# A change to a kernel

A Trainium2 kernel in raw Bass. Each change is traced through the code before it is run; then its result is given, and at the end why.

## The inputs

From the reference program:

~~~python
D_MODEL = 1024
BATCH = 1
SEQ = 256
DEPTH = 1
CHUNK = 64
D_MIX = D_MODEL
N_GROUPS = 4
GROUP_W = D_MIX // N_GROUPS
HEAD_DIM = 64
FOX_HEADS = GROUP_W // HEAD_DIM
FOX_DH = HEAD_DIM
Q_BLOCK = 128
FOX_BIAS_INIT = 2.0
GDN_HEADS = GROUP_W // HEAD_DIM
GDN_DK = HEAD_DIM
GDN_DV = HEAD_DIM
GDN_CONV = 4
HG_HEADS = GROUP_W // HEAD_DIM
HG_DK = HEAD_DIM
HG_DV = HEAD_DIM
HG_KW = HG_HEADS * HG_DK
GLA_HEADS = GROUP_W // HEAD_DIM
GLA_DV = HEAD_DIM
GLA_DK = HEAD_DIM // 2
GLA_KW = GLA_HEADS * GLA_DK
GLA_RANK = 16
GLA_NORM = 16.0
LA_BLOCK = 16
D_FF = ((8 * D_MODEL // 3 + 255) // 256) * 256
FFN_CONV = 3
EPS = 1e-6
IN_SIZES = (
    3 * GROUP_W, FOX_HEADS,
    3 * GROUP_W, GDN_HEADS, GDN_HEADS, GROUP_W,
    HG_KW, HG_KW, GROUP_W, GROUP_W,
    2 * GLA_KW, GROUP_W, GLA_RANK, GROUP_W,
)
IN_COLS = sum(IN_SIZES)
DEPTH_2 = 2
N_A_LAYERS = DEPTH_2 // 2
N_B_LAYERS = DEPTH_2 - N_A_LAYERS
CONV_WIDTH = 3
N_HEADS = 8
HEAD_DIM_2 = D_MODEL // (2 * N_HEADS)
def setup_inputs(seed=0):
    out = dict(first_inputs(seed))
    for name, value in second_inputs(seed + 1).items():
        if name != "x":
            out[name + "_2"] = value
    return out
def setup_inputs(seed=0):
    import zlib
    import numpy as np
    out = dict(_drawn_inputs(seed))
    spreads = {}
    factors = {'fox_b_f': 67.952, 'gla_b_gk': 3.324, 'ffn_conv_b': 2.87, 'g_pre_ple_2': 4.64}
    for name, (base, spread) in spreads.items():
        noise = np.random.default_rng([zlib.crc32(name.encode()), seed]).standard_normal(out[name].shape)
        drawn = base * np.exp(spread * noise) if base else spread * noise
        out[name] = jnp.asarray(drawn.astype(out[name].dtype))
    for name, factor in factors.items():
        out[name] = (out[name] * factor).astype(out[name].dtype)
    return out
~~~

## The kernel

This version passes the check below. Parts that the changes do not touch are left out, as marked.

~~~python
import math
from contextlib import ExitStack
import numpy as np
import concourse.bass as bass
from concourse import mybir
F = mybir.dt.float32
R = mybir.dt.float32r
I32 = mybir.dt.int32
ALU = mybir.AluOpType
ACT = mybir.ActivationFunctionType
AX = mybir.AxisListType.X
P = 128
TOK = 256
# ... lines 14 to 44 left out
MASKS = ("e1", "e2", "e4", "e8", "e16", "e32", "e64", "after", "tri", "ones", "tri_again",
# ... lines 46 to 64 left out
T_PARTS = 5
# ... lines 66 to 91 left out
def build(nc, weights, small_in, x_in, masks_in, ident_in, channel_in, row_in, w_gk_in, p_in, table_in,
          onehot_in, flip_in, last_gain_in, out):
    bias_dram = nc.dram_tensor("bias_by_distance", (N_HEADS, N_DIST), F, kind="Internal").ap()
    with ExitStack() as ctx:
        sems = {}
        def sem(name):
            if name not in sems:
                sems[name] = ctx.enter_context(nc.semaphore(name))
            return sems[name]
# ... lines 101 to 118 left out
        ones = sb("ones", [P, P])
# ... lines 120 to 125 left out
        arena_store = sb("arena", [P, ARENA])
        arena = {"at": 0, "n": 0}
# ... lines 128 to 201 left out
        sq4 = xn.rearrange("p t n -> p (t n)").rearrange("p (b n) -> p b n", b=4)
# ... lines 203 to 227 left out
        sum_y = place([P, 512])
# ... lines 229 to 302 left out
        def y_square(q, i):
            return sum(SQUARES_OF_POST[:q]) + i
        def y_sum(q, i=1):
            return sum(SUMS_OF_POST[:q]) + i
# ... lines 307 to 313 left out
        def _(sp):
# ... lines 315 to 322 left out
            for half, done in enumerate((sem("half_loaded"), raw_loaded[2])):
                part = slice(half * BLK // 2, (half + 1) * BLK // 2)
                sp.dma_start(raw[:, 2, part], weights[1][:, part]).then_inc(done, 16)
# ... lines 326 to 350 left out
        def _(pool):
            own, count = sem("pool_own"), [0]
            def link(ins):
                count[0] += 1
                ins.then_inc(own, 1)
                pool.wait_ge(own, count[0])
            pool.memset(eps[:, :], EPS).then_inc(once("eps_set")[0], 1)
            pool.memset(ones[:, :], 1.0).then_inc(once("ones_set")[0], 1)
# ... lines 359 to 361 left out
            link(pool.memset(table, NEG))
# ... lines 363 to 375 left out
        def _(pe):
# ... lines 377 to 415 left out
                last.then_inc(block_used, 1)
            def add(o, lhs, rhs, start=False, stop=False):
                return pe.matmul(o, lhs, rhs, start=start, stop=stop, skip_group_check=True)
            def columns_by_chunk(p, n0, banks, operand):
                a_hi, a_lo = operand
                for k in range(KC):
                    for lo in range(2):
                        pe.wait_ge(lo_chunk if lo else hi_chunk, chunk_at(p, k))
                        for j, bank in enumerate(banks):
                            slot = (n0 + j) % RING
                            if k == 0 and lo == 0:
                                block_ready(n0 + j)
                            for f in range(2):
                                at = k * 256 + f * P
                                o = PS[:, bank, f * TOK:(f + 1) * TOK]
                                if lo:
                                    last = add(o, w_hi[:, slot, at:at + P], a_lo[:, k, :], False, k == KC - 1)
                                    if k == KC - 1 and f == 1:
                                        last.then_inc(block_used, 1)
                                else:
                                    add(o, w_hi[:, slot, at:at + P], a_hi[:, k, :], k == 0 and f == 0)
                                    add(o, w_lo[:, slot, at:at + P], a_hi[:, k, :])
            def columns_by_part(n0, bank, low_last, middle, chunks=None):
                slot = n0 % RING
                def part(w, lo, first=False, last=False):
                    for f in range(2):
                        o = PS[:, bank, f * TOK:(f + 1) * TOK]
                        for k in range(KC):
                            if chunks is not None and f == 0:
                                pe.wait_ge(lo_chunk if lo else hi_chunk, chunks + k)
                            at = k * 256 + f * P
                            ins = add(o, w[:, slot, at:at + P], h_lo[:, k, :] if lo else h_hi[:, k, :],
                                      first and f == 0 and k == 0, last and k == KC - 1)
                    return ins
                pe.wait_ge(hi_ready, n0 + 1)
                part(w_hi, False, first=True)
                if low_last:
                    pe.wait_ge(lo_ready, n0 + 1)
                    part(w_lo, False)
                    middle()
                    part(w_hi, True, last=True).then_inc(block_used, 1)
                else:
                    part(w_hi, True)
                    middle()
                    pe.wait_ge(lo_ready, n0 + 1)
                    part(w_lo, False, last=True).then_inc(block_used, 1)
            def channel_rows(n0, slot, operand, k0, first, final, bank_of=lambda c: c // 2, signal=True, at_chunk=None,
                             order=range(KC), signals=(1, 3, 5)):
                block_ready(n0)
                a_hi, a_lo = operand
                for c in order:
                    if at_chunk:
                        at_chunk(c)
                    o = PS[:, bank_of(c), (c % 2) * TOK:(c % 2 + 1) * TOK]
                    for kk in range(2):
                        at = kk * D + c * P
                        ws_hi, ws_lo = w_hi[:, slot, at:at + P], w_lo[:, slot, at:at + P]
                        add(o, ws_hi, a_hi[:, k0 + kk, :], first and kk == 0 and c % 2 == 0)
                        add(o, ws_hi, a_lo[:, k0 + kk, :])
                        last = add(o, ws_lo, a_hi[:, k0 + kk, :], False, final and kk == 1)
                    if final and signal and c in signals:
                        last.then_inc(bank_summed, 1)
                last.then_inc(block_used, 1)
            def last_rows(n, operand, q):
                def other_half(c):
                    if c in (5, 7):
                        pe.wait_ge(sem("y_squares"), y_square(q, 4 if c == 5 else 3))
                channel_rows(n, n % RING, operand, 6, False, True, at_chunk=other_half, order=LAST_ORDER,
                             signals=(1, 3, 6, 4, 5))
            def keep_busy(n, bank):
                for _ in range(n):
                    add(PS[:, bank, :], zeros_r[:, 0:P], zeros_r[:, :], True, True)
            def mean_of_x(p, bank, total, by_token=False):
                if p == 0:
                    pe.wait_ge(*once("zeros"))
                pe.wait_ge(sem("x_sum"), p + 1)
                last = add(PS[:, bank, 0:TOK], ones[:, :], total[:, 0:TOK], True, True)
                if by_token:
                    for t in range(TT):
                        last = add(PS[:, bank, TOK + 2 * t:TOK + 2 * t + 2], total[:, t * P:(t + 1) * P], ones[:, 0:2], False, True)
# ... lines 496 to 508 stand in the diff
                pe.wait_ge(sem("y_squares"), y_square(q, 5))
                add(o, ones[:, :], sq4[:, 3, TOK:512], False, True).then_inc(sem("y_ms"), 1)
            def mean_of_products(q):
                pe.wait_ge(sem("x_rstd"), 5)
                o = PS[:, 7, 0:TOK]
                chunk = lambda c: sq4[:, c // 2, (c % 2) * TOK:(c % 2 + 1) * TOK]
                for c in range(KC):
                    pe.wait_ge(sem("y_squares"), y_square(q, c // 2 + 1 if c < 6 else c - 2))
                    last = add(o, ones[:, :], chunk(c), c == 0, c == KC - 1)
                last.then_inc(sem("y_ms"), 1)
            def last_layer(p, q):
                def token_major(slot, operand, k0, b, bank, first, final, high=True, low=True):
                    t, half = divmod(b, 2)
                    tok = slice(t * P, (t + 1) * P)
                    o = PS[:, bank, :]
                    for kk in range(2):
                        at = slice(kk * D + half * 512, kk * D + (half + 1) * 512)
                        hi, lo = (a[:, k0 + kk, tok] for a in operand)
                        if high:
                            add(o, hi, w_hi[:, slot, at], first and kk == 0)
                            last = add(o, lo, w_hi[:, slot, at])
                        if low:
                            last = add(o, hi, w_lo[:, slot, at], False, final and kk == 1)
                    return last
                n = STEP["ple_proj1"]
                block_ready(n)
                for b in range(4):
                    if b == 3:
                        pe.wait_ge(sem("y_rstd"), q + 1)
                    last = token_major(n % RING, (p_hi, p_lo), 0, b, 4 + b, True, True)
                last.then_inc(block_used, 1)
                n = STEP["ple_gate1"]
                gate = lambda j, b: token_major((n + j) % RING, operand_of(p + 1), 2 * j, b, b, j == 0, j == 3)
                for j in range(2):
                    pe.wait_ge(hi_chunk, chunk_at(p + 1, 2 * j + 1))
                    pe.wait_ge(lo_chunk, chunk_at(p + 1, 2 * j + 1))
                    block_ready(n + j)
                    for b in range(4):
                        if j == 0:
                            pe.wait_ge(sem("y_scaled"), T_PARTS * q + 2 + b)
                        last = gate(j, b)
                    last.then_inc(block_used, 1)
                def mean_by_token():
                    pe.wait_ge(sem("x_sum"), p + 2)
                    pe.wait_ge(sem("proj_copied"), 2)
                    for t in range(TT):
                        last = add(PS[:, 4, 2 * t:2 * t + 2], sum_x[:, t * P:(t + 1) * P], ones[:, 0:2], t == 0, True)
                    last.then_inc(sem("x_ms"), 1)
                def turn_x(b):
                    t, half = divmod(b, 2)
                    for c in range(4):
                        last = pe.transpose(PS[:, 4 + b, c * P:(c + 1) * P], x[:, 4 * half + c, t * P:(t + 1) * P], ident[:, :])
                    last.then_inc(sem("mixed_turned"), 1)
                for k in (2 * 2 + 1, KC - 1):
                    pe.wait_ge(hi_chunk, chunk_at(p + 1, k))
                    pe.wait_ge(lo_chunk, chunk_at(p + 1, k))
                pe.wait_ge(hi_ready, n + 3)
                for b in range(2):
                    token_major((n + 2) % RING, operand_of(p + 1), 4, b, b, False, False, low=False)
                pe.wait_ge(lo_ready, n + 3)
                for b in range(2):
                    token_major((n + 2) % RING, operand_of(p + 1), 4, b, b, False, False, high=False)
                mean_by_token()
                block_ready(n + 3)
                gate(3, 0).then_inc(bank_summed, 1)
                gate(3, 1).then_inc(bank_summed, 1)
                pe.wait_ge(sem("x_rstd"), p + 2)
                pe.wait_ge(sem("proj_copied"), 5)
                for b in range(4):
                    turn_x(b)
                gate(2, 2)
                gate(3, 2).then_inc(bank_summed, 1)
                gate(2, 3)
                gate(3, 3).then_inc(bank_summed, 1)
            def turn_mixed(banks):
                for t in range(TT):
                    for j in [2 * b + j for b in banks for j in range(2)]:
                        at = (j % 2) * TOK + t * P
                        last = pe.transpose(PS[:, 4 + j // 2, at:at + P], xn[:, t, j * P:(j + 1) * P], ident[:, :])
                        if t == TT - 1 and j % 2:
# ... lines 589 to 1108 left out
            def heads_mean(j):
# ... lines 1110 to 1112 left out
                mm(PS[:, mean_bank[j], :], ones[:, :], sq4[:, j, :]).then_inc(sem("head_ms"), 1)
# ... lines 1114 to 1154 left out
        def _(act):
# ... lines 1156 to 1159 left out
            def link(ins):
                mark(ins)
                act.wait_ge(own, count[0])
# ... lines 1163 to 1170 left out
            def prepare(p):
                hi = operand_of(p)[0]
                for b in range(4):
# ... lines 1174 to 1179 left out
                    act.activation(sq4[:, b, :], flat(x[:, 2 * b:2 * b + 2, :]), ACT.Square).then_inc(sem("x_squares"), 1)
            def first_chunks():
                for b in range(4):
# ... lines 1183 to 1193 left out
                    act.activation(sq4[:, b, :], flat(x[:, 2 * b:2 * b + 2, :]), ACT.Square).then_inc(sem("x_squares"), 1)
# ... lines 1195 to 1213 left out
            def squares_of_y(u, q, n_used):
                def square(b, half=slice(0, 512)):
                    act.activation(sq4[:, b, half], PS[:, b, half], ACT.Square).then_inc(sem("y_squares"), 1)
# ... lines 1217 to 1233 left out
            def rstd_y(q):
                act.wait_ge(sem("y_ms"), q + 1)
                link(act.activation(r_y, PS[:, 7, 0:TOK], ACT.Ln, scale=1.0 / D, bias=eps[:, :]))
# ... lines 1237 to 1263 left out
            def gates():
# ... lines 1265 to 1271 left out
                link(act.activation(gate_l, gate_z, ACT.Abs))
                link(act.activation(gate_l, gate_l, ACT.Exp, scale=-1.0))
# ... lines 1274 to 1288 left out
            def log_sigmoid(dst, k):
                s = sq[:, (k - 1) * 512:(k - 1) * 512 + dst.shape[1] * dst.shape[2]].rearrange("p (t n) -> p t n", t=TT)
                link(act.activation(s, dst, ACT.Abs))
                link(act.activation(s, s, ACT.Exp, scale=-1.0))
# ... lines 1293 to 1309 left out
            def rstd16(ready, done, scale, n=16):
                act.wait_ge(*once(ready))
                s = stat[:, 8:8 + n]
                link(act.activation(s, s, ACT.Ln, scale=scale, bias=eps[:, :]))
                act.activation(s, s, ACT.Exp, scale=-0.5).then_inc(once(done)[0], 1)
# ... lines 1315 to 1352 left out
            def heads_rstd(k):
                act.wait_ge(sem("group_sums"), k + 1)
                s = stat[:, 8:24]
                link(act.activation(s, s, ACT.Ln, scale=1.0 / DH, bias=eps[:, :]))
# ... lines 1357 to 1597 left out
            def ffn_and_ple(layer, p, q):
# ... lines 1599 to 1621 left out
                done = sem("gate_sigmoid")
                z = (s_gate, hidden, y_gate, y_up)
                for part in range(5):
                    act.wait_ge(sem("ple_z"), 5 * layer + part + 1)
                    v = flat(z[part]) if part < 3 else z[3][:, part - 3, :]
                    act.activation(v, v, ACT.Sigmoid).then_inc(done, 1)
# ... lines 1628 to 1634 left out
            def last_products(q):
# ... lines 1636 to 1640 left out
                def square(b):
                    act.wait_ge(sem("ple_product"), 5 + b + 1)
                    act.activation(sq4[:, b, :], by_quarter[:, b, :], ACT.Square, accum_out=sum_of_squares[:, b:b + 1]) \
                        .then_inc(sem("y_squares"), 1)
                def rstd(t):
                    act.wait_ge(sem("y_squares"), y_square(q, 2 * t + 2))
                    act.wait_ge(sem("y_sum"), y_sum(q, t + 1))
                    r = norm_r[:, t:t + 1]
                    link(act.activation(r, sum_of_squares[:, 2 * t + 1:2 * t + 2], ACT.Ln, scale=1.0 / D, bias=norm_bias[:, t:t + 1]))
# ... lines 1650 to 1662 left out
            def product_squares(layer, q, part):
                act.wait_ge(sem("ple_product"), 5 * layer + part + 1)
                at, n = (512 * part, 512) if part < 3 else (1536 + 256 * (part - 3), 256)
                act.activation(sq4.rearrange("p b n -> p (b n)")[:, at:at + n], flat(prod)[:, at:at + n], ACT.Square) \
                    .then_inc(sem("y_squares"), 1)
# ... lines 1668 to 1694 left out
            def head_squares(j):
                act.wait_ge(sem("heads_out"), j + 1)
                act.activation(sq4[:, j, :], PS[:, (2, 2, 5, 4)[j], :], ACT.Square).then_inc(sem("head_squares"), 1)
            def head_rstd(j):
                act.wait_ge(sem("head_ms"), j + 1)
                s = sq4[:, j, :]
                link(act.activation(s, PS[:, (3, 3, 6, 7)[j], :], ACT.Ln, scale=1.0 / P, bias=eps[:, :]))
# ... lines 1702 to 1766 left out
        def _(dve):
            own, count = sem("dve_own"), [0]
# ... lines 1769 to 1773 left out
            def link(ins):
                mark(ins)
                settle()
# ... lines 1777 to 1792 left out
            def sum_of_x(p, dst):
                dve.wait_ge(sem("x_squares"), 4 * p + 2)
                link(tt(dst, sq4[:, 0, :], sq4[:, 1, :], ALU.add))
                dve.wait_ge(sem("x_squares"), 4 * p + 3)
                link(tt(dst, dst, sq4[:, 2, :], ALU.add))
                dve.wait_ge(sem("x_squares"), 4 * p + 4)
                mark(tt(dst, dst, sq4[:, 3, :], ALU.add))
# ... lines 1800 to 1832 left out
            def sigmoid_rest(v):
                link(ts(v, v, 1.0, None, ALU.add))
# ... lines 1835 to 1864 left out
            def gk_logs():
# ... lines 1866 to 1868 left out
                link(stt(la[:, :, 2, :], la[:, :, 2, :], 0.0, s, ALU.min, ALU.subtract))
# ... lines 1870 to 1902 left out
            def gdn_norms():
                dve.wait_ge(*once("gdn_rstd"))
                link(ts(stat[:, 8:16], stat[:, 8:16], DH ** -0.5, None, ALU.mult))
# ... lines 1906 to 1932 left out
            def gdn_first_inverse():
                dve.wait_ge(sem("m_ready"), 1)
                dve.wait_ge(*once("decay_turned"))
                link(tt(inv, m_gd, units(packed(6), 8), ALU.mult))
                tt(inv, units(packed(-1), 8), inv, ALU.subtract).then_inc(sem("inv_ready"), 1)
            def gdn_first_turned():
# ... lines 1939 to 1942 left out
                link(tt(inv_t, mt_gd, units(packed(0), 8), ALU.mult))
# ... lines 1944 to 1983 left out
            def fox_and_gdn_norm():
# ... lines 1985 to 1987 left out
                link(tt(v, v, s, ALU.mult))
# ... lines 1989 to 2030 left out
            def fox_scale():
                dve.wait_ge(*once("fox_rstd"))
                st = stat[:, 8:24].rearrange("p (t s h) -> p t s h", t=TT, s=2)
                link(ts(st[:, :, 0, :], st[:, :, 0, :], DH ** -0.5, None, ALU.mult))
# ... lines 2035 to 2043 left out
            def fox_out(r):
                dve.wait_ge(sem("fox_probs"), 4 * (r + 1))
                sums = stat[:, 32:40].rearrange("p (t h) -> p t h", t=TT)[:, :, 2 * r:2 * r + 2]
                link(dve.reciprocal(sums, sums))
# ... lines 2048 to 2054 left out
            def la_keys():
# ... lines 2056 to 2059 left out
                link(stt(z, z, 0.0, s, ALU.max, ALU.add))
# ... lines 2061 to 2206 left out
                    dve.wait_ge(bank_summed, bank_sum(u, c // 2 + 1))
                else:
                    dve.wait_ge(block_used, n_used)
            def add_residual(u, n_used):
                def update(c):
                    chunk_done(u, c, n_used)
                    tt(x[:, c, :], x[:, c, :], PS[:, c // 2, (c % 2) * TOK:(c % 2 + 1) * TOK], ALU.add).then_inc(x_chunk, 1)
                update(0)
                update(1)
                chunk_lo(u + 1, 0)
                update(2)
                update(3)
                chunk_lo(u + 1, 1)
                ahead(n_used - 1)
                chunk_lo(u + 1, 2)
                update(4)
                update(5)
                chunk_lo(u + 1, 3)
                update(6)
                update(7)
                for c in range(4, KC):
                    chunk_lo(u + 1, c)
                sum_of_x(u + 1, sum_x)
            def add_post(u, q, y, banks_first=False, between=None):
                scaled, done = sem("y_scaled"), [T_PARTS * q]
                dve.wait_ge(sem("y_rstd"), q + 1)
                def scale(b, half=None):
                    if half is None:
                        tt(y_scaled[b], y(b), units(r_y, 2), ALU.mult).then_inc(scaled, 1)
                    else:
                        tt(y_scaled[b][:, half, :], y(b)[:, half, :], r_y, ALU.mult).then_inc(scaled, 1)
                def update(c):
                    dve.wait_ge(scaled, T_PARTS * q + (c + 1 if c < 2 else c // 2 + 2))
                    stt(x[:, c, :], y_scaled[c // 2][:, c % 2, :], ch("post", KC * q + c), x[:, c, :], ALU.mult, ALU.add) \
                        .then_inc(x_chunk, 1)
                lo = (lambda c: chunk_lo(u + 1, c)) if u < 7 else (lambda c: None)
                scale(0, 0)
                if u + 1 in (3, 5, 6):
                    dve.wait_ge(scaled, T_PARTS * q + 1)
                    hi = operand_of(u + 1)[0]
                    stt(hi[:, 0, :], y_scaled[0][:, 0, :], first_gain, first_x, ALU.mult, ALU.add).then_inc(hi_chunk, 1)
                update(0)
                scale(0, 1)
                if not banks_first:
                    dve.wait_ge(x_chunk, KC * u + 1)
                    lo(0)
                update(1)
                scale(1)
                if banks_first:
                    scale(2)
                    lo(0)
                lo(1) if banks_first else update(2)
                scale(3) if banks_first else lo(1)
                if banks_first:
                    update(2)
                update(3)
                if between is not None:
                    ahead(between)
                if not banks_first:
                    scale(2)
                lo(2)
                if banks_first:
                    lo(3)
                update(4)
                if not banks_first:
                    lo(3)
                update(5)
                if not banks_first:
                    scale(3)
                lo(4)
                update(6)
                lo(5)
                update(7)
                lo(6)
                lo(7)
                if u < 7:
                    sum_of_x(u + 1, sum_x)
            def sum_of_y(q):
                done = sem("y_sum")
                if q in (0, 3):
# ... lines 2287 to 2299 stand in the diff
                dve.wait_ge(sem("y_squares"), y_square(q, 3))
                tt(sum_y, sum_y, sq4[:, 2, :], ALU.add).then_inc(done, 1)
            add_residual(0, STEP["mix_out"] + 4)
            def older_taps(y, src, col, ready):
                for c in range(2):
                    stt(y[:, c, 1:TOK], src[:, c, 0:TOK - 1], channel[:, bass.ds(col(1) + c, 1)], y[:, c, 1:TOK],
                        ALU.mult, ALU.add).then_inc(ready[0], 1)
                dve.wait_ge(ready[0], ready[1])
                for c in range(2):
                    ins = stt(y[:, c, 2:TOK], src[:, c, 0:TOK - 2], channel[:, bass.ds(col(0) + c, 1)], y[:, c, 2:TOK],
                              ALU.mult, ALU.add)
                return ins
            def ffn(f, p):
                n0 = STEP[f"ffn{f}"]
                conv = PC[f"ffn_conv{f}"]
                def split_of(n_base, step, i):
                    split(n_base + step * i, n_base % RING)
                def read(z, bank, done, q, n_used):
                    dve.wait_ge(block_used, n_used)
                    tt(z, pair(bank), units(r_x[:, 0:TOK], 2), ALU.mult).then_inc(done, 1)
                    dve.wait_ge(done, q + (PAIRS * f + 1))
                def read_wide(z, bank, done, q, n_used, copied):
                    dve.wait_ge(block_used, n_used)
                    dve.wait_ge(sem("low_copied"), copied)
                    tt(z, PS[:, bank:bank + 2, 0:TOK], low, ALU.add).then_inc(sem("parts_added"), 1)
                    dve.wait_ge(sem("parts_added"), copied)
                    tt(z, z, units(r_x[:, 0:TOK], 2), ALU.mult).then_inc(done, 1)
                    dve.wait_ge(done, q + (PAIRS * f + 1))
                def gate(q):
                    dve.wait_ge(sem("gate_last_tap"), q + (PAIRS * f + 1))
                    older_taps(y_gate, z_gate, lambda tap: 2 * q + (conv + tap * 2 * FT),
                               (sem("first_taps"), 4 * q + (4 * PAIRS * f + 2))).then_inc(sem("gate_convolved"), 1)
                def up(q):
                    dve.wait_ge(sem("up_last_tap"), q + (PAIRS * f + 1))
                    older_taps(y_up, z_up, lambda tap: 2 * q + (conv + tap * 2 * FT + FT),
                               (sem("first_taps"), 4 * q + (4 * PAIRS * f + 4))).then_inc(sem("up_convolved"), 1)
                    dve.wait_ge(sem("up_convolved"), q + (PAIRS * f + 1))
                    dve.wait_ge(sem("gate_silu"), q + (PAIRS * f + 1))
                    tt(hidden, s_gate, y_up, ALU.mult).then_inc(sem("hidden_ready"), 1)
                def hid_part(q, odd):
                    dve.wait_ge(sem("hidden_hi"), q + (PAIRS * f + 1))
                    tt(hid[odd][1], hidden, hid[odd][0].bitcast(F), ALU.subtract).then_inc(sem("hidden_split"), 1)
                def triple(q, n_base, step, i, odd):
                    read_wide(z_gate, 4, sem("gate_read"), q, n_base + 1 + step * i, 2 * q + (low_base(f) - 4))
                    split_of(n_base + 3, step, i)
                    gate(q)
                    read_wide(z_up, 6, sem("up_read"), q, n_base + 2 + step * i, 2 * q + (low_base(f) - 3))
                    split_of(n_base + 4, step, i)
                    up(q)
                    split_of(n_base + 5, step, i)
                    hid_part(q, odd)
                ahead(n0)
                fold_sum(sum_x)
                ahead(n0 + 1)
                dve.wait_ge(sem("x_rstd"), p + 1)
                read(z_gate, 4, sem("gate_read"), 0, n0 + 1)
                ahead(n0 + 2)
                gate(0)
                read(z_up, 5, sem("up_read"), 0, n0 + 2)
                ahead(n0 + 3)
                up(0)
                read(z_gate, 6, sem("gate_read"), 1, n0 + 3)
                ahead(n0 + 4)
                hid_part(0, 0)
                gate(1)
                read(z_up, 7, sem("up_read"), 1, n0 + 4)
                ahead(n0 + 5)
                up(1)
                read_wide(z_gate, 4, sem("gate_read"), 2, n0 + 5, low_base(f) + 1)
                hid_part(1, 1)
                if f:
                    dve.wait_ge(sem("p_hi"), f)
                    tt(p_lo, p_tok, p_hi.bitcast(F), ALU.subtract).then_inc(sem("p_split"), 1)
                gate(2)
                ahead(n0 + 6)
                read(z_up, 6, sem("up_read"), 2, n0 + 6)
                up(2)
                ahead(n0 + 7)
                hid_part(2, 0)
                with dve.Fori(1, 5) as i:
# ... lines 2380 to 2389 left out
            for i in range(4):
# ... lines 2391 to 2419 left out
                if i == 0:
                    link(tt(z_gate, pair(SC_BANKS[0][2]), units(r_x[:, 0:TOK], 2), ALU.mult))
                else:
                    add_parts(z_gate, SC_BANKS[i][2], n + 3, WIDE + 3 * i)
                    link(tt(z_gate, z_gate, units(r_x[:, 0:TOK], 2), ALU.mult))
# ... lines 2425 to 2477 left out
            def last_products(z, q):
# ... lines 2479 to 2485 left out
                def bias(t):
                    dve.wait_ge(sem("y_squares"), y_square(q, 2 * t + 1))
                    ts(norm_bias[:, t:t + 1], sum_of_squares[:, 2 * t:2 * t + 1], 1.0 / D, EPS, ALU.mult, ALU.add) \
                        .then_inc(sem("y_sum"), 1)
# ... lines 2490 to 2517 left out
            def lambda_sums():
                lv4 = rows("lambda", 256).rearrange("p (a b d) -> p a b d", a=2, b=2)
                lj = lg1[0].rearrange("p a n -> p (a n)")[:, 0:P].rearrange("p (a d) -> p a d", a=2)
                link(tt(lj, lv4[:, :, 0, :], lv4[:, :, 1, :], ALU.mult))
                dve.tensor_reduce(lam[:, 0:2], lj, AX, ALU.add).then_inc(sem("lambda_sums"), 1)
            def lambda_minus():
                dve.wait_ge(*once("lambda_exps"))
                link(tt(lam[:, 2:3], lam[:, 1:2], lam[:, 0:1], ALU.subtract))
                link(ts(lam[:, 3:4], lam[:, 2:3], -LAMBDA_INIT, None, ALU.add))
# ... lines 2527 to 2549 left out
            def combine(h):
# ... lines 2551 to 2554 left out
                link(dve.reciprocal(a[:, 8:12], a[:, 4:8]))
# ... lines 2556 to 2563 left out
            def head_norm(j):
                dve.wait_ge(sem("head_rstd"), j + 1)
                stt(q_t[:, 2 * j:2 * j + 2, :], pair((2, 2, 5, 4)[j]), 1.0 - LAMBDA_INIT,
                    sq4[:, j, :].rearrange("p (c n) -> p c n", c=2), ALU.mult, ALU.mult).then_inc(sem("heads_normed"), 1)
# ... lines 2568 to 2675 left out
def mask_table():
# ... lines 2677 to 2679 left out
    one = {"tri": r <= c, "ones": r >= 0 * c, "after": r > c, "blk_tri": same & (r <= c), "blk_after": same & (r > c),
# ... lines 2681 to 2728 left out
~~~

## The check

Each version is built for the chip and then run in the instruction-level simulator with its race detector on. The run must end, and the outputs must be finite and agree with the reference within bounds. A version can fail by a data race, a semaphore race, a deadlock, NaN or inf, wrong values, a read of memory that it has not written, or a refusal by the build. The simulator fills memory that was never written with NaN and refuses most reads of bytes that still belong to an earlier tile. The race detector takes semaphore waits and drains, with what follows from them, as order. Queue order serves between TensorE's matmuls and transposes, except in the row-tile case below; on another engine it does not order a compute instruction's write after an earlier compute instruction's read, whatever the distance. It also counts as data races, when nothing orders them, two engines on one PSUM bank and 32-partition quadrant, reads included; two matmuls from different row tiles of one tiling mode into one bank and quadrant; and two Pool instructions in which different Q7 cores both read or both write the same 16 partitions, the cores being counted from each operand's start partition. A wait on an engine's compute instruction covers its earlier compute instructions. Most reads of SBUF or PSUM bytes last written under another tensor's name are refused, padding included.

## Change 1, to the kernel above

~~~diff
--- before.py
+++ after.py
@@ -496,13 +496,17 @@
                 last.then_inc(sem("x_ms"), 1)
             def mean_of_y(q):
                 o = PS[:, 7, 0:TOK]
-                pe.wait_ge(sem("y_sum"), y_sum(q))
-                add(o, ones[:, :], sum_y[:, 0:TOK], True)
                 if q in (0, 3):
+                    pe.wait_ge(sem("y_squares"), y_square(q, 5))
+                    add(o, ones[:, :], sq4[:, 2, TOK:512], True)
+                    pe.wait_ge(sem("y_sum"), y_sum(q))
+                    add(o, ones[:, :], sum_y[:, 0:TOK])
                     pe.wait_ge(sem("y_squares"), y_square(q, 6))
                     add(o, ones[:, :], sq4[:, 3, TOK:512], False, True).then_inc(sem("y_ms"), 1)
                     keep_busy(8, 4)
                     return
+                pe.wait_ge(sem("y_sum"), y_sum(q))
+                add(o, ones[:, :], sum_y[:, 0:TOK], True)
                 add(o, ones[:, :], sum_y[:, TOK:512])
                 pe.wait_ge(sem("y_squares"), y_square(q, 4))
                 add(o, ones[:, :], sq4[:, 3, 0:TOK])
@@ -2287,13 +2291,10 @@
                     total = sum_y[:, 0:TOK]
                     dve.wait_ge(sem("y_squares"), y_square(q, 2))
                     link(tt(sum_y, sq4[:, 0, :], sq4[:, 1, :], ALU.add))
-                    link(tt(total, total, sum_y[:, TOK:512], ALU.add))
-                    dve.wait_ge(sem("y_squares"), y_square(q, 3))
-                    link(tt(total, total, sq4[:, 3, 0:TOK], ALU.add))
                     dve.wait_ge(sem("y_squares"), y_square(q, 4))
-                    link(tt(total, total, sq4[:, 2, 0:TOK], ALU.add))
-                    dve.wait_ge(sem("y_squares"), y_square(q, 5))
-                    tt(total, total, sq4[:, 2, TOK:512], ALU.add).then_inc(done, 1)
+                    both = sum_y.rearrange("p (a n) -> p a n", a=2)
+                    link(tt(both, both, sq4[:, 2:4, 0:TOK], ALU.add))
+                    tt(total, total, sum_y[:, TOK:512], ALU.add).then_inc(done, 1)
                     return
                 dve.wait_ge(sem("y_squares"), y_square(q, 2))
                 link(tt(sum_y, sq4[:, 0, :], sq4[:, 1, :], ALU.add))
~~~

### Trace

1. Hunks in order.
 - PE `mean_of_y(q)`, q in (0, 3): the first matmul into `PS[:, 7, 0:TOK]` now reads `sq4[:, 2, TOK:512]` after `y_square(q, 5)`. The `sum_y` matmul follows, then the unchanged `sq4[:, 3, TOK:512]` matmul. For other q the wait and the first add move below the branch.
 - DVE `sum_of_y(q)`, q in (0, 3): three linked 256-wide adds and the waits for squares 3 and 5 go. One linked add over `both`, a [128, 2, 256] view of `sum_y`, comes in, then the closing add with `done`.

2. Which square number stands for which region? `square` does `ACT.Square` from `PS[:, b, half]` to `sq4[:, b, half]`, one increment each. The call order is in left-out lines, but the removed code pins it: count 2 guarded rows 0 and 1, count 3 guarded `sq4[:, 3, 0:TOK]`, count 4 guarded `sq4[:, 2, 0:TOK]`, count 5 guarded `sq4[:, 2, TOK:512]`, and count 6 guards `sq4[:, 3, TOK:512]` on PE. `last_rows` agrees: chunk 5 (bank 2, upper half) waits for square 4 and chunk 7 (bank 3, upper half) for square 3, so that the lower half of each bank has been read first.

3. New PE read. Bytes `sq4[:, 2, 256:512]` come from ACT's square 5, and the PE waits for exactly that count. For q=0 the base is 0, so the wait is for 5 and the last one for 6. For q=3 the base is the sum of the first three entries of `SQUARES_OF_POST`. The read is ordered after its writer.

4. New DVE read. `sq4[:, 2:4, 0:TOK]` has shape [128, 2, 256]: row 2 lower half (square 4) and row 3 lower half (square 3). The wait is for 4, and both squares are ACT instructions, so 4 covers 3. At that moment ACT may be writing row 2's and row 3's upper halves, columns 256 to 511, which are disjoint bytes. No overlap with the operand.

5. Do the totals still hold every term once? Call the halves 0a, 0b, and so on. After the first add, `sum_y` = [0a+1a | 0b+1b]. The new add makes [0a+1a+2a | 0b+1b+3a]. The last add puts their sum in the lower half: 0a+1a+2a+0b+1b+3a. The PE adds 2b first and 3b last. All eight chunks, once each. The old code had 2b in `total` instead. The difference is only rounding order.

6. DVE hazards of its own. The first `link` completes before the wait for 4 and the new add. The in-place add reads and writes the same elements at the same positions, so overlap at an offset does not arise. The second `link` waits before `total` reads `sum_y[:, TOK:512]`. The final add increments `y_sum` once, as before. `link` takes its target from `count[0]`, advanced by `mark`, so fewer links lower both sides together. No constant printed refers to `dve_own`.

7. Operands. `sum_y` comes from `place([P, 512])`; "p (a n)" with a=2 gives n=256, with unit inner step. Both inputs are in SBUF and start at partition 0, so the quadrant concern does not arise. For the matmul, N is 256 and the right operand is from the same tensor as `sq4[:, 3, TOK:512]`, already multiplied by `ones` in this function. Legal in dtype and size.

8. Accumulation in bank 7. The start flag is on the 2b matmul, the next two have no start, and the last has stop. The Trainium skill's PSUM page says a first-flag matmul clears the bits of the whole bank over the written quadrants, then later ones add. The three matmuls hit the same 256 columns, and no other matmul in the function stands between them on PE. `keep_busy(8, 4)` uses bank 4 and comes after. The partial 2b is preserved.

9. Does an earlier start of the bank 7 write meet another engine's access? Before, the first write followed `y_sum`, which covered every earlier DVE instruction; now it follows only ACT's square 5 and what ACT and PE already waited for.
 - At q=3, `head_rstd(3)` reads `PS[:, 7]` on ACT before the squares, so the `y_squares` wait covers it. `head_norm` on DVE reads banks 2, 2, 5, 4.
 - At q=0, the gate reads in the four-trip loop (`pair(SC_BANKS[0][2])`, then `add_parts` for i=1, 2, 3) are DVE reads that may include bank 7. They feed the operand whose chunks 6 and 7 `last_rows` multiplies with `k0 = 6`. The PE cannot have done those rows before the last operand was made from those reads, and square 5 needs those rows. The exact operand waits are in left-out lines, but the data dependence is needed by the rows themselves.
 - While squares run, ACT reads banks 2 and 3 only, and DVE's new adds touch SBUF only. The bank is free by dependence.

10. Deadlock? `last_rows` issues c=5 after square 4 and c=7 after square 3; square 5 needs c=5 and square 6 needs c=7. PE then waits for 5, for `y_sum`, for 6. DVE's increment needs only 4. ACT does not wait for `y_sum` in `rstd_y`, but for `y_ms`. There is no cycle, and the order of PE's two waits does not matter.

11. Removed waits. DVE no longer knows of square 5 at the end of `sum_of_y`. Its next use of the result is `add_post`, which waits for `y_rstd`, set by ACT after `y_ms`, set after square 6. Reuse of `sq4` by ACT follows `rstd_y`'s wait for `y_ms`, whose matmul completes after the new 2b read. `sum_y` is rewritten by DVE for the next q only after `y_rstd`. All stay covered.

12. Other q. The moved wait and add are the same two lines, reached in the same order directly after the `if`. Unchanged behaviour for q = 1 and the rest.

13. Weighing. No fault was found. The riskiest new access is the earlier first write to `PS[:, 7, 0:TOK]`, closed by `pe.wait_ge(sem("y_squares"), y_square(q, 5))` together with the operand dependence of the last rows; the remaining doubt is in the left-out readers of bank 7. The forecast is a pass.

Verdict before the run: it passes the check (chance of passing: 90 in 100).

### Result

The version passed the check. It also gave the right result on a Trainium2 chip.

## Why change 1 passed

A near version failed with a data race:

~~~text
RaceCondition: Single-core race (core 0)
WRITE(arena) without proper synchronization with prior op READ(arena) which is PE instruction #4977, but this WRITE is only synchronized with PE instructions through #4952.
Prior Instruction I-4200 :  PE Matmult out=[dt.float32@PS_set+3584:[[4096, 128], [1, 256]]] in=[dt.float32@arena_set+8196:[[24344, 128], [1, 256]], dt.float32@ones_set:[[128, 128], [1, 128]]] start_tensor_calc=False stop_tensor_calc=False tile_size=(128, 128) tile_position=(0, 0) 
[cut]
~~~

From that version to this one:

~~~diff
--- before.py
+++ after.py
@@ -506,4 +506,6 @@
                     keep_busy(8, 4)
                     return
+                pe.wait_ge(sem("y_sum"), y_sum(q))
+                add(o, ones[:, :], sum_y[:, 0:TOK], True)
                 add(o, ones[:, :], sum_y[:, TOK:512])
                 pe.wait_ge(sem("y_squares"), y_square(q, 4))
~~~

The new code splits `mean_of_y` by q, so each path needs its own ordering before it reads `sum_y`. For q outside (0, 3), `pe.wait_ge(sem("y_sum"), y_sum(q))` and the starting `add(o, ones[:, :], sum_y[:, 0:TOK], True)` now follow the early `return`. The wait holds PE until DVE's last `tt(...).then_inc(done, 1)`.

The near version lacked both lines there. Its message names a PE Matmult with output `PS_set+3584`, which is 7 × 512, bank 7, 256 columns wide, `start_tensor_calc=False`, reading `arena` and `ones`. That fits the then-first `add(o, ones[:, :], sum_y[:, TOK:512])`. The conflicting write is likely a DVE write of `sum_y`; the text does not name it. It was synchronized with PE only through #4952, before #4977. The rule, from the check and the message, is that a read and a write on two engines need a semaphore order. Missing the start add would also have dropped a term and the bank's start flag.

For q in (0, 3), `y_square(q, 5)` guards the new PE read, `y_square(q, 4)` guards both lower halves for DVE, and `y_sum(q)` guards the total. All eight chunks enter once.

The trace in hindsight. The forecast was right. No step that the verdict rests on is false. One clause of step 9 is too narrow: `square` reads `PS[:, b, half]`, so ACT also reads banks 0 and 1 for the first squares, not banks 2 and 3 only; none of these is bank 7, so the conclusion stands. Step 12 names the lines that the near version lacked, but gives them only a short check of placement; the risk ranked first in step 13, the earlier write to bank 7, is not the one that the near run shows. Steps 3 to 5 decide the (0, 3) path: counts 5 and 4, and eight chunks each used once. The bank 7 argument in step 9 rests on left-out lines, both for the order of the head work before q=3 and for the gate readers before q=0; the simulator pass settles that doubt for the check. The right result on the chip is evidence for that run, not proof of that order.

To carry over. When a shared wait and starting matmul are moved below an early-return branch, check that every path still has the wait before its first read of the shared sum, and its own start flag. Then count each summed chunk once per path.
